# Reassigning PSUM banks in the attention and output loop: scores, PV, the Fourier output matmul and the norm sums, with deferred squares

A Trainium2 kernel in Tile, reviewed for correctness before it was run.

## The reference

~~~python
import jax, jax.numpy as jnp
from jax import lax
import numpy as np
D_MODEL = 1024
BATCH = 1
SEQ = 256
DEPTH = 1
DEC_BATCH = 1
DEC_SEQ = 2048
PAST_LEN = 128
GRID_W = 64
WIN_ROWS = 8
WIN_COLS = 16
NA_HEADS = 8
NA_HEAD_DIM = D_MODEL // 16
NA_WIDTH = NA_HEADS * NA_HEAD_DIM
F_GROUPS = 8
F_GROUP_DIM = D_MODEL // 16
F_WIDTH = F_GROUPS * F_GROUP_DIM
MIX_WIDTH = NA_WIDTH + F_WIDTH
IN_WIDTH = 4 * NA_WIDTH + 2 * F_WIDTH
Q_BLOCK_COLS = 16
N_COL_BLOCKS = GRID_W // Q_BLOCK_COLS
K_SLAB_COLS = 2 * Q_BLOCK_COLS
RMS_EPS = 1e-6
NEG_INF = -1e30
kernel_name = 'hybrid_na_fourier_encoder'
def rms_norm(x, g):
    xf = x.astype(jnp.float32)
    inv = lax.rsqrt(jnp.mean(xf * xf, axis=-1, keepdims=True) + RMS_EPS)
    return (xf * inv * g.astype(jnp.float32)).astype(x.dtype)
def _column_geometry():
    q_cols = np.arange(GRID_W).reshape(N_COL_BLOCKS, Q_BLOCK_COLS)
    win_start = np.clip(q_cols - WIN_COLS // 2, 0, GRID_W - WIN_COLS)
    slab_start = np.clip(np.arange(N_COL_BLOCKS) * Q_BLOCK_COLS - WIN_COLS // 2,
                         0, GRID_W - K_SLAB_COLS)
    slab_cols = slab_start[:, None] + np.arange(K_SLAB_COLS)[None, :]
    kc = slab_cols[:, None, :]
    valid = (kc >= win_start[:, :, None]) & (kc < win_start[:, :, None] + WIN_COLS)
    col_off = np.clip(kc - q_cols[:, :, None] + WIN_COLS - 1, 0, 2 * WIN_COLS - 2)
    return slab_cols, valid, col_off
def neighbourhood_attention(q, k, v, rpb):
    b, s, _ = q.shape
    rows = s // GRID_W
    kr = min(WIN_ROWS, rows)
    slab_cols, valid, col_off = _column_geometry()
    to_grid = lambda t: t.reshape(b, rows, GRID_W, NA_HEADS, NA_HEAD_DIM)
    qg, kg, vg = to_grid(q), to_grid(k), to_grid(v)
    bias_table = rpb.astype(jnp.float32)
    scale = NA_HEAD_DIM ** -0.5
    def one_row(r):
        rs = jnp.clip(r - kr // 2, 0, rows - kr)
        q_row = lax.dynamic_index_in_dim(qg, r, axis=1, keepdims=False)
        q_blk = q_row.reshape(b, N_COL_BLOCKS, Q_BLOCK_COLS, NA_HEADS, NA_HEAD_DIM)
        k_slab = lax.dynamic_slice_in_dim(kg, rs, kr, axis=1)[:, :, slab_cols]
        v_slab = lax.dynamic_slice_in_dim(vg, rs, kr, axis=1)[:, :, slab_cols]
        logits = jnp.einsum('bjqhd,bijkhd->bhjqik', q_blk, k_slab).astype(jnp.float32) * scale
        row_off = rs + jnp.arange(kr) - r + WIN_ROWS - 1
        bias = bias_table[:, row_off[None, None, :, None], col_off[:, :, None, :]]
        logits = jnp.where(valid[:, :, None, :], logits + bias, NEG_INF)
        shp = logits.shape
        p = jax.nn.softmax(logits.reshape(shp[:4] + (kr * K_SLAB_COLS,)), axis=-1).reshape(shp)
        out = jnp.einsum('bhjqik,bijkhd->bjqhd', p.astype(v.dtype), v_slab)
        return out.reshape(b, GRID_W, NA_WIDTH)
    out = lax.map(one_row, jnp.arange(rows))
    return jnp.swapaxes(out, 0, 1).reshape(b, s, NA_WIDTH)
def fourier_mix(u, w_f, b_f):
    b, s, _ = u.shape
    ug = u.astype(jnp.float32).reshape(b, s, F_GROUPS, F_GROUP_DIM)
    spec = jnp.fft.fft2(ug, axes=(1, 3), norm='ortho')
    mixed = spec.real.reshape(b, s, F_WIDTH).astype(u.dtype)
    return mixed @ w_f + b_f
def encoder_layer(x, w_in, rpb, w_fourier, b_fourier, g_pre, g_na, g_f, w_out, g_post):
    h = rms_norm(x, g_pre)
    proj = h @ w_in
    q, k, v, z_a, u_f, z_f = jnp.split(
        proj, [NA_WIDTH, 2 * NA_WIDTH, 3 * NA_WIDTH, 4 * NA_WIDTH, 4 * NA_WIDTH + F_WIDTH], axis=-1)
    y_a = neighbourhood_attention(q, k, v, rpb)
    y_f = fourier_mix(u_f, w_fourier, b_fourier)
    mixed = jnp.concatenate([rms_norm(y_a, g_na) * jax.nn.silu(z_a),
                             rms_norm(y_f, g_f) * jax.nn.silu(z_f)], axis=-1)
    out = mixed @ w_out
    return x + rms_norm(out, g_post)
def setup_inputs(seed: int = 0) -> dict:
    key = jax.random.key(seed)
    ks = jax.random.split(key, 12)
    f32 = jnp.float32
    nrm = lambda k, shp: jax.random.normal(k, shp, f32)
    return {
        'x_prompt': nrm(ks[0], (BATCH, SEQ, D_MODEL)),
        'x_sample': nrm(ks[1], (DEC_BATCH, DEC_SEQ, D_MODEL)),
        'w_in': nrm(ks[2], (DEPTH, D_MODEL, IN_WIDTH)) * D_MODEL ** -0.5,
        'rpb': nrm(ks[3], (DEPTH, NA_HEADS, 2 * WIN_ROWS - 1, 2 * WIN_COLS - 1)) * 0.5,
        'w_fourier': nrm(ks[4], (DEPTH, F_WIDTH, F_WIDTH)) * F_WIDTH ** -0.5,
        'b_fourier': nrm(ks[5], (DEPTH, F_WIDTH)) * 0.01,
        'g_pre': 1.0 + 0.1 * nrm(ks[6], (DEPTH, D_MODEL)),
        'g_na': 1.0 + 0.1 * nrm(ks[7], (DEPTH, NA_WIDTH)),
        'g_f': 1.0 + 0.1 * nrm(ks[8], (DEPTH, F_WIDTH)),
        'w_out': nrm(ks[9], (DEPTH, MIX_WIDTH, D_MODEL)) * MIX_WIDTH ** -0.5,
        'g_post': 1.0 + 0.1 * nrm(ks[10], (DEPTH, D_MODEL)),
    }
def reference(x_prompt, x_sample, w_in, rpb, w_fourier, b_fourier, g_pre, g_na, g_f, w_out, g_post):
    y_prompt = x_prompt
    y_sample = x_sample
    for l in range(DEPTH):
        y_prompt = encoder_layer(y_prompt, w_in[l], rpb[l], w_fourier[l], b_fourier[l],
                                 g_pre[l], g_na[l], g_f[l], w_out[l], g_post[l])
        y_sample = encoder_layer(y_sample, w_in[l], rpb[l], w_fourier[l], b_fourier[l],
                                 g_pre[l], g_na[l], g_f[l], w_out[l], g_post[l])
    return (y_prompt, y_sample)
_drawn_inputs = setup_inputs
def setup_inputs(seed=0):
    import zlib
    import numpy as np
    out = dict(_drawn_inputs(seed))
    spreads = {}
    factors = {'b_fourier': 7.811}
    for name, (base, spread) in spreads.items():
        noise = np.random.default_rng([zlib.crc32(name.encode()), seed]).standard_normal(out[name].shape)
        drawn = base * np.exp(spread * noise) if base else spread * noise
        out[name] = __import__('jax').numpy.asarray(drawn.astype(out[name].dtype))
    for name, factor in factors.items():
        out[name] = (out[name] * factor).astype(out[name].dtype)
    return out
~~~

## The kernel before

This version passed the check below.

Parts that the change does not touch are left out, as marked.

~~~python
from collections import deque
from contextlib import ExitStack
import numpy as np
import concourse.bacc as bacc
import concourse.bass as bass
import concourse.tile as tile
from concourse import mybir
from concourse.bass_utils import run_bass_kernel_spmd
F32 = mybir.dt.float32
F32R = mybir.dt.float32r
AF = mybir.ActivationFunctionType
ALU = mybir.AluOpType
PSUM = bass.MemoryType.PSUM
DRAM = bass.MemoryType.DRAM
TP, TS = 256, 2048
T = TP + TS
D = 1024
KC = 8
NA = 512
EPS = 1e-6
BIG = 1e30
NCOL = 1168
NG = 13
NK = 16
BP = (3, 5)
WP = (7, 9, 11)
HALF = ((0, 28), (4, 8), (12, 16), (20, 24))
KW = (24, 32, 32, 24)
KC0 = (0, 8, 24, 40)
KP0 = (0, 8, 24, 32)
ORD = ((0, 1, 2, 3, 4, 5, 6, 7, 8, 9, 10), (8, 9, 10, 0, 1, 2, 3, 4, 5, 6, 7))
YB = 2
NS = 2
PB = 2
WB = 2
SQ = 288
VB = 6
ZB = 4
MAN = {mybir.EngineType.Activation, mybir.EngineType.DVE, mybir.EngineType.Pool, mybir.EngineType.SP}
# ... lines 40 to 163 left out
def build(tc, A, O):
# ... lines 165 to 167 left out
    cst = es.enter_context(tc.tile_pool(name="cst", bufs=1))
    dr = es.enter_context(tc.tile_pool(name="dr", bufs=1, space=DRAM))
    qD = dr.tile([4, 128, T], F32, name="qD")
    kD = dr.tile([4, 128, T], F32, name="kD")
    vD = [dr.tile([32, w, 512], F32, name="vD%d" % i) for i, w in enumerate(KW)]
    vP = dr.tile([4, 4, 32, 512], F32, name="vP")
    zD = dr.tile([2, 512, T], F32, name="zD")
    ZD = dr.tile([128, 16, 512], F32, name="ZD")
    uD = dr.tile([TP, 512], F32, name="uD")
    vN, uN = [dr.tile([2, 32, 32, 512], F32, name=n) for n in ("vN", "uN")]
    sD = dr.tile([5, 128, 4, 512], F32, name="sD")
    xD = dr.tile([7, 128, 4, 512], F32, name="xD")
    oD = dr.tile([T, D], F32, name="oD")
    yD = dr.tile([2, 4, 128, T], F32, name="yD")
    woD = dr.tile([2, 2, 4, 128, D], F32, name="woD")
    tD = dr.tile([4, 128, 2, 1520], F32, name="tD")
    ident = cst.tile([128, 128], F32, name="ident")
    ones = cst.tile([128, 1], F32, name="ones")
    nc.vector.memset(ones, 1.0)
    epst = cst.tile([128, 1], F32, name="epst")
    nc.vector.memset(epst, EPS)
    gpre = cst.tile([128, KC], F32, name="gpre")
    gmix = cst.tile([128, KC], F32, name="gmix")
    bfs = cst.tile([128, 4], F32, name="bfs")
    invt = cst.tile([128, 18], F32, name="invt")
    invf = cst.tile([128, 18], F32, name="invf")
    inva = cst.tile([128, 18], F32, name="inva")
    dnyq = cst.tile([128, 2], F32, name="dnyq")
    cm = cst.tile([128, 80], F32, name="cm")[:, :64].rearrange("p (b x) -> p b x", b=2)
    pf = ExitStack()
    gp = es.enter_context(tc.tile_pool(name="gp", bufs=NG))
    ph = ExitStack()
    hp = ph.enter_context(tc.tile_pool(name="hp", bufs=1))
    st = ph.enter_context(tc.tile_pool(name="st", bufs=2))
    ps = es.enter_context(tc.tile_pool(name="ps", bufs=3, space=PSUM))
    mmc = [0]
    def mmt(n):
        x = mmc[0] % 5 > 2
        mmc[0] += 1
        return ps.tile([128, n], F32, tag="t" if x else "a", name="mm", bufs=2 if x else 3)
    onesq = hp.tile([128, 128], F32, name="onesq")
    csm = hp.tile([128, 80], F32, name="csm")
    rmask = hp.tile([128, 16], F32, name="rmask")
    ssq = hp.tile([128, 32], F32, name="ssq")
    nc.gpsimd.memset(onesq, 1.0)
    def gt(shape, dtype, name):
        return gp.tile(shape, dtype, tag="g", name=name)
    def load(shape, src, name):
        t = gt(shape, F32, name)
        nc.sync.dma_start(t, src)
        return t
    US = [128, 2, 512]
    BS = [128, KC, 128]
    W = {"v": [], "u": []}
    wt = []
    wn = [0]
    def k8(dtype, name, shape=(128, 4, 512)):
        return hp.tile(list(shape), dtype, tag="k8", name=name, bufs=NK)
    def chunk():
# ... lines 227 to 229 left out
        return wt[-1][:, (wn[0] - 1) % 4]
    def split_w(m, src, ks=range(2)):
        for k in ks:
            h, l = chunk(), chunk()
# ... lines 234 to 245 left out
    PL = [(None, b) for b in range(2)] + [(s, b) for s in range(NS) for b in range(2)]
# ... lines 247 to 251 left out
    def xload(c):
        xs[c] = load(BS, xsrc(c), "xr")
    def x_split(c, ks=slice(0, 8), cast=nc.scalar.copy):
        if c not in xh:
            xh[c] = gt(BS, F32R, "xh"), gt(BS, F32R, "xl")
# ... lines 257 to 269 left out
    def row_scales(c0, n):
        t, y, s = [st.tile([128, 8], F32, tag="r" + x, name="r" + x, bufs=1)[:, :n] for x in "tys"]
# ... lines 272 to 290 left out
    def spread_group(sg):
        ivp[sg] = [ps.tile([128, 512], F32, tag="b", name="iv", bufs=2) for b in range(2)]
        for b in range(2):
            spread(ivp[sg][b], 2 + 8 * sg + 4 * b, 4)
    def p_mm(m, c, kps):
        if (m, c) not in acc:
            acc[m, c] = ps.tile([128, 512], F32, tag="b", name="mm", bufs=2) if (m, c) == ("u", 2) else mmt(512)
# ... lines 298 to 300 left out
    def vu_out(m, c):
        s, b = PL[c]
        o = st.tile([128, 512], F32, tag="f", name=m + "o", bufs=3)
# ... lines 304 to 318 left out
    VC = ((0, 0, 0, 24, 0), (1, 0, 8, 24, 0), (1, 1, 0, 8, 24), (2, 0, 24, 8, 0), (2, 1, 0, 24, 8), (3, 1, 8, 24, 0))
# ... lines 320 to 323 left out
    def u_load(n2):
        t = uu_[n2] = hp.tile([128, 2, 512], F32R, tag="vw", name="ut", bufs=3)
# ... lines 326 to 331 left out
    def u_stage1(n2):
        t = uu_.pop(n2)
        pz = ps.tile([128, 512], F32, tag="b", name="pz", bufs=2)
        mm3(nc, pz, f1h, f1l, t[:, 0], t[:, 1], True, True)
        z = st.tile([128, 512], F32, tag="f", name="z", bufs=3)
# ... lines 337 to 390 left out
    RV, RU = [], []
# ... lines 392 to 408 left out
    def op_split(j):
        r = op_[j][1]
        h = op_[j][0] = [gt(US, F32R, "vh"), hp.tile([128, 2, 512], F32R, tag="vw", name="vh", bufs=3)]
# ... lines 412 to 421 left out
    def et(name):
        return st.tile([128, 512], F32, tag="e", name=name, bufs=6)
    def vu(sg, S, hooks):
# ... lines 425 to 431 left out
        for i, (j, s) in enumerate(seq):
# ... lines 433 to 453 left out
            else:
                o = st.tile([128, 512], F32, tag="f", name="vuo", bufs=3)
# ... lines 456 to 462 left out
    ASRC = ((0, 0), (0, 1), 1, 0, (1, 0), (1, 1), (0, 1))
# ... lines 464 to 517 left out
    hot = ps.tile([128, 128], F32, tag="c", name="hot", bufs=1)
    for i in range(9):
        nc.tensor.matmul(hot, onesq, onesq, start=True, stop=True)
    warm = cst.tile([128, 1], F32, name="warm")
    f1 = st.tile([128, 128], F32, name="f1", bufs=1)
    f1h = st.tile([128, 128], F32R, name="f1h", bufs=1)
    f1l = st.tile([128, 128], F32R, name="f1l", bufs=1)
# ... lines 525 to 611 left out
    for c in range(3, 6):
# ... lines 613 to 640 left out
        if c == 3:
            ivt = ps.tile([128, 256], F32, tag="c", name="ivt", bufs=1)
# ... lines 643 to 645 left out
    for b in range(16):
# ... lines 647 to 670 left out
        o = st.tile([128, 256], F32, tag="f", name="f", bufs=3)
# ... lines 672 to 718 left out
    for i in range(16):
# ... lines 720 to 734 left out
        o = [st.tile([128, 1024], F32, tag="f", name="f", bufs=3) for x in range(2)]
        uu = {}
        def e_(name):
            uu[name] = st.tile([128, 512], F32, tag="e", name=name, bufs=6)
            return uu[name]
        def dst(f, b):
            if kind % 2 == 0:
                return o[f].rearrange("p (x b c) -> p b x c", b=2, c=32)[:, b]
            if kind == 1:
                return o[f][:, 512 * b:512 * b + 512]
            return o[f].rearrange("p (y b x c) -> p y x b c", y=2, b=2, c=16)[:, b]
        def src(a):
            if kind % 2 == 0:
                return a.rearrange("p (x c) -> p x c", c=32)
# ... lines 749 to 851 left out
    kp = es.enter_context(tc.tile_pool(name="kp", bufs=2, side="right"))
    tp = es.enter_context(tc.tile_pool(name="tp", bufs=1, side="right"))
    tp.tile([128, 72], F32, name="pad")
    jl = es.enter_context(tc.tile_pool(name="jl", bufs=3, side="right"))
    pq_ = ExitStack()
    sqp = pq_.enter_context(tc.tile_pool(name="sqp", bufs=1, side="right"))
    sqs = sqp.tile([128, T], F32, name="sqs")
    ab = pf.enter_context(tc.tile_pool(name="ab", bufs=1))
    ptb = [ps.tile([128, 512], F32, tag="t", name="ptb", bufs=2) for i in range(2)]
# ... lines 861 to 863 left out
    sm = pg.enter_context(tc.tile_pool(name="smF", bufs=1))
    f256 = sm.tile([128, 2, 258], F32, name="f256")
    nc.sync.dma_start(f256, A["f256"])
    up = sm.tile([128, 2, 512], F32, name="up")
    nc.sync.dma_start(up, uD.rearrange("(t p) c -> p t c", p=128))
    zgs.append(load_z(3))
    cs2 = sm.tile([128, 2, 64], F32, name="cs2")
    nc.sync.dma_start(cs2, A["cs"])
    c32 = sm.tile([128, 4, 96], F32, name="c32")
    nc.sync.dma_start(c32, A["c32"])
    wf = sm.tile([128, 4, 512], F32, name="wf")
    nc.sync.dma_start(wf, A["wf"])
    AB = []
    for m in range(2):
        AB.append([ab.tile([128, 2, 1280], F32R, name=f"ab{x}{m}") for x in "hl"])
    a32 = ab.tile([96, NCOL], F32R, name="a32")
    AC = [[x[:, c % 2] for x in AB[c // 2]] for c in range(4)]
    def split_ps(dh, dl, src, vec=False):
        nc.vector.tensor_copy(dh, src) if vec else nc.scalar.copy(dh, src)
        nc.vector.tensor_tensor(out=dl, in0=src, in1=dh.bitcast(F32), op=ALU.subtract)
    def dft(p, c, pairs):
        sts = [(p[32 * r:32 * r + 32], slice(256, 512, 8)) for r in range(3)] if c == 4 else \
            [(p, slice(c * 128, c * 128 + 128))]
        for out, cols in sts:
            for x, (z, d) in enumerate(pairs):
                nc.tensor.matmul(out, z[:, cols], d, start=x == 0, stop=x == len(pairs) - 1)
    def split_ab(gq, c, view, p):
        if c < 4:
            split_ps(view(AC[c][0]), view(AC[c][1]), p, gq == 0 and c < 3)
# ... lines 893 to 896 left out
    def stage2(gq, zg, c):
# ... lines 898 to 900 left out
        p = ps.tile([np_, 4, 64], F32, tag="c" if x else "b", name="pab", bufs=1 if x else 2)
# ... lines 902 to 905 left out
        if gq == 0:
            p = ps.tile([np_, 1], F32, tag="a", name="pny")
            dft(p, c, [(zg[0], dnyq[:, m:m + 1])])
            split_ab(gq, c, lambda a: a[:, 1024:1025], p)
        if gq == 2:
            p = ps.tile([np_, 129], F32, tag="a", name="pup")
            dft(p, c, [(up[:, t], f256[:, t, 129 * m:129 * m + 129]) for t in range(2)])
            split_ab(gq, c, lambda a: a[:, 1025:1154], p)
    PQ = []
    w32 = ab.tile([96, 512], F32R, name="w32")
    def pq(m, c):
        if c == 0:
            PQ.append([gt([128, 2, 512], F32R, "pq" + x) for x in "hl"])
        p = ps.tile([128, 512], F32, tag="a", name="ppq")
# ... lines 920 to 922 left out
    def pq32():
        p = ps.tile([96, 512], F32, tag="a", name="ppq")
# ... lines 925 to 935 left out
    def load_k(pr):
        k = KK[pr] = kp.tile([128, T], F32, tag="kh", name="kk")
        for x in range(2):
            ts = slice(x * (T // 2), (x + 1) * (T // 2))
            nc.sync.dma_start(k[:, ts], kD[pr, :, ts])
    KK = {}
    TB = {}
    def load_t(pr, kind):
        t = TB[pr, kind] = tp.tile([128, 2400], F32, tag="tb", name="tb", bufs=2)
# ... lines 945 to 949 left out
    def mask_p(pr):
        v = TB[pr, 0][:, :512].rearrange("p (b x c) -> p b x c", b=2, c=32)
        nc.gpsimd.tensor_tensor(out=v, in0=cm.unsqueeze(2).to_broadcast([128, 2, 8, 32]), in1=v, op=ALU.subtract)
    def group(pr, i):
        if i == 0:
            return dict(pr=pr, R=None, ts=slice(0, TP), nr=4, kw=(32, 32))
        R, hc = divmod(i - 1, 2)
        return dict(pr=pr, R=R, hc=hc, ts=slice(TP + 512 * R, TP + 512 * R + 512), nr=11 if R else 8,
                    kw=KW[2 * hc:2 * hc + 2])
    def halves(g):
        a, b = HALF[g["R"]]
        return [(0, 256, a)] if b == a + 4 and b % 16 else [(0, 128, a), (128, 128, b)]
    def prep(g):
        pr = g["pr"]
        ql = g["q"] = jl.tile([128, 256], F32, tag="q", name="q", bufs=4)
        if g["R"] is None:
            nc.sync.dma_start(ql, qD[pr, :, :TP])
            return
# ... lines 968 to 971 left out
    VU = {}
    def unit(g, u):
        v = VU[g["hc"], u] = jl.tile([128, 2, 2, 128], F32, tag="v", name="v", bufs=VB)
        for b, w in enumerate(g["kw"]):
            n = 4 * w
            nc.sync.dma_start(v[:n, b], vD[2 * g["hc"] + b][8 * u:8 * u + 8, :, g["pr"] * 128:g["pr"] * 128 + 128]
                              .rearrange("(j r) c e -> (r c) j e", j=2))
    def prep_v(g):
        cs = slice(g["pr"] * 128, g["pr"] * 128 + 128)
        R = g["R"]
        za = g["za"] = jl.tile([128, 256], F32, tag="za", name="za", bufs=ZB)
        if R is None:
            v = jl.tile([128, 2, 2, 128], F32, tag="v", name="v", bufs=VB)
            nc.sync.dma_start(v.rearrange("p b x e -> p (b x) e"), vP.rearrange("k r c e -> (r c) k e")[:, :, cs])
            nc.sync.dma_start(za, zD[1, cs, :TP])
            g["ch"] = [[((0, 128),) * 2]] * 2
            g["pp"] = [(0, x, 128, v, x, True, True) for x in range(2)]
            g["pp"] = [g["pp"]] * 2
            return
# ... lines 991 to 993 left out
        for w in g["kw"]:
            n, m = 4 * w, 3 * w
            if R:
                A, B = VU[g["hc"], R - 1], VU[g["hc"], R]
                g["ch"].append([((0, n), (0, m)), ((n, n), (m, n)), ((2 * n, m), (m + n, n))])
                g["pp"].append([(1, None, n, A, 1, True, False), (2, 0, m, B, 0, False, False),
                                (2, 1, n, B, 0, False, False), (0, 0, n, A, 0, False, False),
                                (0, 1, m, B, 1, False, True)])
            else:
                g["ch"].append([((0, n),) * 2, ((n, n),) * 2])
                g["pp"].append([(j, x, n, VU[g["hc"], 3 * x], j, j == 0, j == 1) for x in range(2) for j in range(2)])
        for x, n, r in halves(g):
            t0 = TP + 1024 * (r // 16) + 512 * g["hc"] + 32 * (r % 16)
            nc.sync.dma_start(za[:, x:x + n], zD[1, cs, t0:t0 + n])
    def scores(g):
        nr = g["nr"]
        kk = KK[g["pr"]].rearrange("p (r c) -> p r c", c=64)
        if "w" in g:
            sp = [ps.tile([128, 352], F32, tag="c", name="s", bufs=1), *ptb,
                  ps.tile([128, 352], F32, tag="a", name="s", bufs=3)]
        else:
            sp = [ps.tile([128, 352], F32, tag="c" if x == 3 else "a", name="s", bufs=1 if x == 3 else 3)
                  for x in range(4)]
        R = g["R"]
        for b, w in enumerate(g["kw"]):
            if R is None:
                seq = [(y, 0, 4, 0, KP0[2 * b + y]) for y in range(2)]
            else:
# ... lines 1022 to 1024 left out
            for y, k, n, j, c0 in seq:
                for h in range(2):
                    hs = slice(64 * h, 64 * h + 64)
                    nc.tensor.matmul(sp[2 * b + h][64 * y:64 * y + 64, j * w:(j + n) * w],
                                     g["q"][hs, 128 * b + 64 * y:128 * b + 64 * y + 64],
                                     kk[hs, k:k + n, c0:c0 + w], start=True, stop=True)
        g["s"] = sp
        if "w" in g:
            return
        wide = [w == 32 and (g["R"] is not None or b) for b, w in enumerate(g["kw"])]
        g["w"] = [jp.tile([128, 2, 352 if x else 264], F32, tag="ww" if x else "wn", name="w", bufs=WB) for x in wide]
        g["m"] = [jp.tile([128, 8], F32, tag="m", name="m", bufs=4) for b in range(2)]
    def rows(a, w):
        return a.rearrange("p (i x) -> p i x", x=w)
    def bias_max(g, b, h):
        nr, w = g["nr"], g["kw"][b]
        n = nr * w
        if g["R"] is None:
            tv = rows(TB[g["pr"], 0][:, (2 * b + h) * n:(2 * b + h) * n + n], w)
        else:
# ... lines 1045 to 1052 left out
    def soft(g, b):
        m = g["m"][b]
        nc.vector.reciprocal(m[:, 4:6], m[:, 2:4])
        for h in range(2):
            w = g["w"][b][:, h, :g["nr"] * g["kw"][b]]
            nc.gpsimd.tensor_scalar(w, w, m[:, 4 + h:5 + h], 1.0, ALU.mult, ALU.mult)
    G = [group(pr, i) for pr in range(4) for i in range(9)]
    sc = kp.tile([128, T], F32, tag="kl", name="sc", bufs=1)
# ... lines 1061 to 1066 left out
    load_t(0, 1)
    wo1 = [[gt([128, 2, 512], F32R, "wo1") for c in range(4)] for n in range(2)]
    for n in range(2):
        for c in range(4):
            nc.sync.dma_start(wo1[n][c].bitcast(F32),
                              woD[1, :, c, :, n * 512:n * 512 + 512].rearrange("x p d -> p x d"))
    prep(G[2])
    prep(G[3])
    pg = ExitStack()
    sm = pg.enter_context(tc.tile_pool(name="smY", bufs=2))
    sqy = pq_.enter_context(tc.tile_pool(name="sqy", bufs=1, side="right"))
    y0 = sqy.tile([128, 2, 4, 128], F32, name="y0")
    for t, (g, x) in enumerate(zip(G, (0, 512))):
        g["w"] = []
        for w in g["kw"]:
            n = 2 * g["nr"] * w
            g["w"].append(sc[:, x:x + n].rearrange("p (h x) -> p h x", h=2))
            x += n
        g["m"] = [sqy.tile([128, 8], F32, name="m%d%d" % (t, b)) for b in range(2)]
    def y_mm(e, ti):
        n = 386 if ti == 2 else 384
        cs = slice(384 * ti, 384 * ti + n)
        p1 = ps.tile([128, 512], F32, tag="a", name="py1")
        p2 = ps.tile([128, 512], F32, tag="b", name="py2", bufs=2)
        es_ = slice(e * 128, e * 128 + 128)
        for m, p in ((0, p1), (1, p2)):
            for c in range(2):
                mm3(nc, p[:, :n], PQ[m][0][:, c, es_], PQ[m][1][:, c, es_],
                    AB[m][0][:, c, cs], AB[m][1][:, c, cs], c == 0, m == 1 and c == 1)
            if m == (e == 0 and ti == 2):
                nc.tensor.matmul(p1[:, :n], w32[:, es_], a32[:, cs], start=False, stop=True)
        return p1, p2, n
    def y_out(e, ti, p1, p2, n, f=None):
        t1 = sm.tile([128, 386], F32, tag="t1", name="t1", bufs=3)
        nc.scalar.activation(t1[:, :n], p1[:, :n], AF.Identity, bias=bfs[:, e:e + 1])
        if f:
            f()
        def comb(out, sl, op, view=None):
            a, b = t1[:, sl], p2[:, sl]
            if view is not None:
# ... lines 1107 to 1143 left out
    for e in range(4):
        Y = sqy.tile([128, T], F32, tag="Y", name="Y", bufs=2)
        if e < 3:
# ... lines 1147 to 1156 left out
            for i in range(T // SQ if e < 2 else 1):
# ... lines 1158 to 1160 left out
                elif e == 2:
                    sq = sm.tile([128, SQ], F32, tag="sqf", name="sqf", bufs=2)
                    nc.scalar.activation(sq[:, :TP], Y[:, :TP], AF.Square)
                    nc.gpsimd.tensor_tensor(out=sqs[:, :TP], in0=sqs[:, :TP], in1=sq[:, :TP], op=ALU.add)
                else:
                    sq = sm.tile([128, SQ], F32, tag="sqf", name="sqf", bufs=2)
# ... lines 1167 to 1171 left out
        scores(G[0])
        first_soft(G[0], lambda: y_out(e, 2, *py))
        py = y_mm(e, 0)
        y0h = gt([128, 2, 4, 128], F32R, "y0h")
        y0h = [y0h[:, 0], y0h[:, 1]]
        nc.vector.tensor_tensor(out=y0[:, 0, 3], in0=Y[:, :128], in1=y0[:, 1, 3], op=ALU.mult)
        sq = sm.tile([128, SQ], F32, tag="sqf", name="sqf", bufs=2)
        y_out(e, 0, *py, lambda: (nc.scalar.copy(y0h[0], y0[:, 0]),
                                  nc.scalar.activation(sq[:, :TP], Y[:, :TP], AF.Square)))
        nc.vector.tensor_tensor(out=y0h[1], in0=y0[:, 0], in1=y0h[0].bitcast(F32), op=ALU.subtract)
        soft(G[0], 0)
# ... lines 1183 to 1187 left out
        first_soft(G[1])
        nc.vector.tensor_tensor(out=sqs[:, :TP], in0=sqs[:, :TP], in1=sq[:, :TP], op=ALU.add)
        soft(G[1], 0)
        y_out(e, 1, *py)
# ... lines 1192 to 1194 left out
    jp = pt.enter_context(tc.tile_pool(name="jp", bufs=2))
    sm = pt.enter_context(tc.tile_pool(name="smA", bufs=2))
    ysq = sm.tile([128, T + 64], F32, name="ysq", bufs=1)
    gpb = sm.tile([128, D], F32, name="gpb", bufs=1)
    V = nc.vector
    def rsq_ops(dst, ssum, n, scale):
        l, y, s, t = [sm.tile([128, n], F32, tag="d%s%d" % (x, n), name="d" + x, bufs=1) for x in "lyst"]
# ... lines 1202 to 1204 left out
        def second():
            V.tensor_tensor(out=t, in0=y, in1=y, op=ALU.mult)
            V.tensor_tensor(out=t, in0=t, in1=s, op=ALU.mult)
            V.scalar_tensor_tensor(out=dst, in0=t, scalar=1.5, in1=y, op0=ALU.add, op1=ALU.mult)
        later.append(second)
    later = []
    def run_later():
        while later:
            later.pop(0)()
    ftiles = [{"t": t, "half": 1} for t in range(18)]
    atiles = [{"t": t, "half": 0, "i": i} for i, t in enumerate((0, 1, 2, 3, 16, 17, *range(4, 16)))]
    def ys_load(d):
        t, half = d["t"], d["half"]
        ts = slice(t * 128, t * 128 + 128)
        d["raw"] = sm.tile([128, 4, 128], F32, tag="yr", name="yr", bufs=3)
        nc.sync.dma_start(d["raw"], yD[half, :, :, ts].rearrange("c p t -> p c t"))
        if half:
            d["z"] = sm.tile([128, 4, 128], F32, tag="yz", name="yz", bufs=1)
            nc.sync.dma_start(d["z"], zD[0, :, ts].rearrange("(c p) t -> p c t", p=128))
    def ys_mul(d):
        if d["half"]:
            nc.gpsimd.tensor_tensor(out=d["raw"], in0=d["raw"], in1=d["z"], op=ALU.mult)
    def y_parts(d):
        d["h"] = sm.tile([128, 4, 128], F32R, tag="yh", name="yh", bufs=3)
        d["l"] = sm.tile([128, 4, 128], F32R, tag="yl", name="yl")
    def y_hi(d):
        if "h" not in d:
            d["h"] = sm.tile([128, 4, 128], F32R, tag="yh", name="yh", bufs=3)
        nc.scalar.copy(d["h"], d["raw"])
    def y_lo(d):
        if "l" not in d:
            d["l"] = sm.tile([128, 4, 128], F32R, tag="yl", name="yl")
        V.tensor_tensor(out=d["l"], in0=d["raw"], in1=d["h"].bitcast(F32), op=ALU.subtract)
    def ys_split(d):
        y_hi(d)
        y_lo(d)
    def out_mm(d, n, js, p, w):
        for j in js:
            c, x = divmod(j, 3)
            nc.tensor.matmul(p, (d["l"] if x == 2 else d["h"])[:, c], w(n, int(x == 1), c), start=j == 0, stop=j == 11)
    def of_load(d):
        d["of"] = gt([128, D], F32, "of")
        nc.sync.dma_start(d["of"], oD[d["t"] * 128:d["t"] * 128 + 128, :])
    def xt_load(d):
        d["xt"] = gt([128, D], F32, "xt")
        nc.sync.dma_start(d["xt"], A["xn"][d["t"] * 128:d["t"] * 128 + 128, :])
    def f_mm(d, n):
        d["p", n] = ptb[n]
        out_mm(d, n, range(12), ptb[n], lambda n, x, c: wo1[n][c][:, x])
    def a_mm(d, n):
        x = n or d is atiles[0]
        p = ps.tile([128, 512], F32, tag="a" if x else "b", name="po", bufs=3 if x else 2)
        d["p", n] = p
        out_mm(d, n, range(12), p, lambda n, x, c: WO[x][:, c, n * 512:n * 512 + 512])
    def f_evac(d, n):
        t, p = d["t"], d.pop(("p", n))
        if n == 0:
            d["o"] = gt([128, D], F32, "ofs")
        o = d["o"]
        ns = slice(n * 512, n * 512 + 512)
        if n:
            nc.scalar.activation(o[:, ns], p, AF.Copy, scale=invf[:, t:t + 1])
            nc.sync.dma_start(oD[t * 128:t * 128 + 128, :], o)
        else:
            V.tensor_scalar(o[:, ns], p, invf[:, t:t + 1], None, ALU.mult)
    def f_norm(ts):
        p = ps.tile([128, 18], F32, tag="a", name="pfn", bufs=3)
        for t in ts:
            nc.tensor.matmul(p[:, t:t + 1], sqs[:, t * 128:t * 128 + 128], ones, start=True, stop=True)
        ts = slice(ts[0], ts[-1] + 1)
        rsq_ops(invf[:, ts], p[:, ts], ts.stop - ts.start, 1.0 / 512)
    def a_norm(ds):
        p = ps.tile([128, 128], F32, tag="a", name="pna", bufs=3)
        for j, d in enumerate(ds):
            nc.tensor.matmul(p[:, j:j + 1], ysq[:, d["i"] * 128:d["i"] * 128 + 128], ones, start=True, stop=True)
        n = len(ds)
        rsq_ops(inva[:, ds[0]["i"]:ds[0]["i"] + n], p[:, :n], n, 1.0 / 512)
    def transp(g, short):
        g["pt"] = []
        for b, ch in enumerate(g["ch"]):
            m = len(ch)
            z = ch[0][0][1]
            o = jp.tile([128, 2, 384], F32, tag="pt", name="pt", bufs=PB)
            for j, c in enumerate(ch):
                for h in range(2):
                    for y, (c0, nk) in enumerate(c):
                        ys, x = slice(64 * y, 64 * y + 64), 64 * (h * m + j)
                        nc.tensor.transpose(ptb[2 * b + y][:nk, x:x + 64], g["w"][b][ys, h, c0:c0 + nk], ident[ys, ys])
            ov = o.rearrange("p h (j y x) -> p y h j x", y=2, x=64)
            for y, copy in ((0, nc.scalar.copy), (1, nc.scalar.copy if b and short else V.tensor_copy)):
                copy(ov[:z, y, :, :m], ptb[2 * b + y][:z, :128 * m].rearrange("p (h j x) -> p h j x", h=2, x=64))
            g["pt"].append(o)
    yt = {}
    def pv(g, short):
        pr, R = g["pr"], g["R"]
        p = ps.tile([128, 2, 128], F32, tag="a" if short else "c", name="pv", bufs=3 if short else 1)
        for b, pp in enumerate(g["pp"]):
            for j, y, nk, v, x, first, last in pp:
                o = slice(0, 128) if y is None else slice(64 * y, 64 * y + 64)
                for h in range(2):
                    hs = slice(64 * h, 64 * h + 64)
                    nc.tensor.matmul(p[hs, b, o], v[:nk, b, x, hs], g["pt"][b][:nk, h, j * 128 + o.start:j * 128 + o.stop],
                                     start=first, stop=last)
        ts = g["ts"]
        if R is None:
            hc = 0
            za = g["za"].rearrange("p (b r x c) -> p b x r c", b=2, x=2, c=16)
            view = lambda a: a.rearrange("p (r b x c) -> p b x r c", b=2, x=2, c=16)
            cut = lambda a: a.rearrange("p b (x r c) -> p b x r c", x=2, c=16)
            cuts = lambda a: [a[:, b] for b in range(2)]
        else:
            cuts = lambda a: [a]
            hc = g["hc"]
            za = g["za"].rearrange("p (r b c) -> p b r c", b=2, c=16)
            view = lambda a: a.rearrange("p (r x b c) -> p x b r c", x=2, b=2, c=16)[:, hc]
            cut = lambda a: a.rearrange("p b (r c) -> p b r c", c=16)
        p4 = cut(p)
        both = lambda f, *a: [f(*x) for x in zip(*(cuts(y) for y in a))]
        if hc == 0:
            yt[0] = jp.tile([128, 512], F32, tag="y", name="y", bufs=YB)
        y = yt[0][:, :ts.stop - ts.start]
        both(lambda o, i, z: V.tensor_tensor(out=o, in0=i, in1=z, op=ALU.mult), view(y), p4, za)
        if pr == 0:
            both(lambda o, i: nc.scalar.activation(o, i, AF.Square), view(ysq[:, ts]), p4)
        else:
            sq = jp.tile([128, 256], F32, tag="sqa", name="sqa", bufs=2)
            s4 = cut(sq.rearrange("p (b x) -> p b x", b=2))
            nc.scalar.activation(sq, p.rearrange("p b x -> p (b x)"), AF.Square)
            both(lambda o, i: nc.gpsimd.tensor_tensor(out=o, in0=o, in1=i, op=ALU.add), view(ysq[:, ts]), s4)
        if R is None or hc:
            if R == 0:
                for x, r in enumerate(HALF[0]):
                    nc.sync.dma_start(yD[0, pr, :, TP + 64 * r:TP + 64 * r + 256], y[:, 256 * x:256 * x + 256])
            else:
                t0 = 0 if R is None else TP + 64 * HALF[R][0]
                nc.sync.dma_start(yD[0, pr, :, t0:t0 + y.shape[1]], y)
    WO = []
    NT = {4: range(2, 4), 8: range(4, 8), 10: range(8, 13), 12: range(13, 18)}
    YSQ = {2: [(Y2, 256, 512), (Y, 256, 512), (Y2, 512, 1024)], 4: [(Y2, 1024, 1664), (Y, 512, 1110)],
           6: [(Y2, 1664, 2304), (Y, 1110, 1708)], 8: [(Y, 1708, 2304)]}
    ftiles[0]["h"], ftiles[0]["l"] = y0h
    y_parts(ftiles[1])
    ftiles[1]["raw"], ftiles[1]["z"] = y0[:, 0], y0[:, 1]
    nc.sync.dma_start(yD[1, 3, :, TP:], Y[:, TP:])
    f_mm(ftiles[0], 0)
    f_norm(range(2))
    ys_mul(ftiles[1])
    ptb += [ps.tile([128, 512], F32, tag="b", name="ptb", bufs=2) for x in range(2)]
    for x in range(2, 4):
        V.memset(ptb[x], 0.0)
    run_later()
    f_evac(ftiles[0], 0)
    f_mm(ftiles[0], 1)
    ys_split(ftiles[1])
    f_evac(ftiles[0], 1)
    ys_load(ftiles[2])
    prep_v(G[2])
    prep(G[4])
    prep(G[5])
    for k in range(2, len(G) + 2):
        pr, i = divmod(k, 9)
        g, p, f = G[k] if k < len(G) else None, G[k - 1] if k <= len(G) else None, G[k - 2]
        if pr < 3:
            if i == 3:
                load_k(pr + 1)
            if i == 5:
                load_t(pr + 1, 0)
        if 0 < pr < 4 and i == 0:
            load_t(pr, 1)
        if k == 9:
            nc.sync.dma_start(gpb, pbc(A["gpost"]))
        if k == 23:
            wp = pt.enter_context(tc.tile_pool(name="wp", bufs=1, side="right"))
            WO.extend(wp.tile([128, 4, D], F32R, name="w0%d" % x) for x in range(2))
        if 24 <= k < 32:
            y = k - 24
            nc.sync.dma_start(WO[y % 2][:, y // 2].bitcast(F32), woD[0, y % 2, y // 2])
        x = k // 2
        transp(f, k % 2)
        if k % 2:
            if g:
                scores(g)
# ... lines 1387 to 1391 left out
            else:
                a_mm(atiles[0], 1)
        else:
            if k > 2:
# ... lines 1396 to 1398 left out
            if g:
# ... lines 1400 to 1408 left out
                if x < 17:
                    ys_mul(ftiles[x + 1])
                if x < 16:
                    ys_load(ftiles[x + 2])
                f_mm(ftiles[x], 0)
            else:
                soft(p, 1)
                a_mm(atiles[0], 0)
            if k in NT:
                f_norm(NT[k])
            if k in (32, 34, 36):
                a_norm(atiles[{32: slice(6), 34: slice(6, 10), 36: slice(10, 14)}[k]])
            if g:
                f_mm(ftiles[x], 1)
                soft(g, 0)
            run_later()
            if g:
                f_evac(ftiles[x], 0)
                soft(g, 1)
            for v, x0, x1 in YSQ.get(k, []):
                nc.scalar.activation(v[:, x0:x1], v[:, x0:x1], AF.Square)
                V.tensor_tensor(out=sqs[:, x0:x1], in0=sqs[:, x0:x1], in1=v[:, x0:x1], op=ALU.add)
            if x < 17:
                ys_split(ftiles[x + 1])
            elif x == 17:
                ys_split(atiles[0])
            if g:
                f_evac(ftiles[x], 1)
        if pr < 3 and i == 7:
            mask_p(pr + 1)
        pv(f, k % 2)
        if k == 12:
            pq_.close()
        if k + 1 < len(G):
            prep_v(G[k + 1])
        if k + 4 < len(G):
            prep(G[k + 4])
        if k == 28:
            xk = [kp.tile([128, T], F32, tag=x, name="xk", bufs=n) for x, n in (("kh", 2), ("kl", 1))]
        if 32 <= k < 36:
            x, d = k - 32, atiles[k - 32]
            d["xt"] = xk[x // 2][:, x % 2 * D:x % 2 * D + D]
            nc.sync.dma_start(d["xt"], A["xn"][d["t"] * 128:d["t"] * 128 + 128, :])
        if k == 32:
            ys_load(atiles[0])
        if k in (34, 35):
            ys_load(atiles[k - 33])
            of_load(atiles[k - 34])
        if k == 36:
            ys_split(atiles[1])
    def evac(d, p, ns, q):
        of, sa = d["of"], d["sa"]
        V.scalar_tensor_tensor(out=of[:, ns], in0=p, scalar=inva[:, d["i"]:d["i"] + 1], in1=of[:, ns],
                               op0=ALU.mult, op1=ALU.add)
        jk = sm.tile([128, 512], F32, tag="jk", name="jk", bufs=1)
        nc.scalar.activation(jk[:, :ns.stop - ns.start], of[:, ns], AF.Square, accum_out=sa[:, q:q + 1])
    def a_evac(d, n):
        if n == 0:
            d["sa"] = sm.tile([128, 6], F32, tag="sa", name="sa")
        evac(d, d.pop(("p", n)), slice(n * 512, n * 512 + 512), n)
    def part_sum(sa):
        V.tensor_scalar(sa[:, 2:3], sa[:, 0:1], 1.0 / D, EPS, ALU.mult, ALU.add)
        V.tensor_scalar(sa[:, 4:5], sa[:, 2:3], -0.5, None, ALU.mult)
    def guess(d, q=1):
        sa = d["sa"]
        r = d["r"] = sm.tile([128, 4], F32, tag="sr", name="sr")
# ... lines 1475 to 1482 left out
    def residual(d, n):
        of, xt, s = d["of"], d["xt"], d["r"][:, 0:1]
        ns = slice(n * 512, n * 512 + 512)
        if "og" in d:
            V.scalar_tensor_tensor(out=xt[:, ns], in0=d["og"][:, ns], scalar=s, in1=xt[:, ns], op0=ALU.mult,
                                   op1=ALU.add)
        else:
            V.scalar_tensor_tensor(out=of[:, ns], in0=ptb[n], scalar=s, in1=of[:, ns], op0=ALU.mult, op1=ALU.mult)
            nc.gpsimd.tensor_tensor(out=xt[:, ns], in0=of[:, ns], in1=xt[:, ns], op=ALU.add)
        nc.sync.dma_start(O["yo"][d["t"] * 128:d["t"] * 128 + 128, ns], xt[:, ns])
    def last_tile(d, b):
        og = d["og"] = gt([128, D], F32, "og")
        nc.gpsimd.tensor_tensor(out=og[:, :512], in0=d["of"][:, :512], in1=gpb[:, :512], op=ALU.mult)
        for q, ns in enumerate((slice(512, 896), slice(896, 1024))):
            p = ps.tile([128, 384], F32, tag="a", name="pl", bufs=3)[:, :ns.stop - ns.start]
            for j in range(12):
                c, x = divmod(j, 3)
                nc.tensor.matmul(p, (d["l"] if x == 2 else d["h"])[:, c], WO[x == 1][:, c, ns], start=j == 0,
                                 stop=j == 11)
            if q == 0:
                factor(b)
                residual(b, 0)
            evac(d, p, ns, 1 + 2 * q)
        residual(b, 1)
        sa = d["sa"]
        V.tensor_scalar(sa[:, 0:1], sa[:, 0:1], sa[:, 1:2], None, ALU.add)
        part_sum(sa)
        guess(d, 3)
        V.tensor_tensor(out=og[:, 512:], in0=ptb[1], in1=d["of"][:, 512:], op=ALU.mult)
        factor(d, 3)
        for n in range(2):
            residual(d, n)
    for j, d in enumerate(atiles):
        if j + 3 < 18:
            ys_load(atiles[j + 3])
        for x in range(2, 5) if j == 0 else (j + 4,):
            if x < 18:
                of_load(atiles[x])
                if x > 3:
                    xt_load(atiles[x])
        if j:
            a_mm(d, 0)
        if j == 1:
            a_norm(atiles[14:])
            run_later()
        a_evac(d, 0)
        if j + 2 < 18:
            y_hi(atiles[j + 2])
        if j == 0:
            for n in range(2):
                nc.scalar.copy(ptb[n], gpb[:, n * 512:n * 512 + 512])
        if j == 17:
            last_tile(d, atiles[16])
            break
        if j:
# ... lines 1538 to 1549 left out
def kernel(**inputs):
    arrays = {**layout({k: np.asarray(v) for k, v in inputs.items()}), **constants()}
    nc = bacc.Bacc("TRN2", target_bir_lowering=False, num_devices=1, dynamic_dma_scratch_size=1024)
    A = {k: nc.dram_tensor(k, v.shape, mybir.dt.from_np(v.dtype), kind="ExternalInput").ap()
         for k, v in arrays.items()}
    O = {"yo": nc.dram_tensor("yo", (T, D), F32, kind="ExternalOutput").ap()}
# ... lines 1556 to 1561 left out
~~~

## The change

The change rearranges the eight PSUM banks of the main loop so that score tiles, PV and the Fourier output product stop competing for the same slots. Scores borrow `ptb[0]`, PV always owns tag `c`, and the Fourier output product moves to `ptb[2]` and `ptb[3]`. The squares of the PV result run one trip later, behind the next transposes. The column sums for the norms are split into two 64-row halves in separate banks and added on VectorE, and they are issued after PV with an adjusted schedule.

~~~diff
--- before.py
+++ after.py
@@ -1011,10 +1011,9 @@
         if "w" in g:
             sp = [ps.tile([128, 352], F32, tag="c", name="s", bufs=1), *ptb,
                   ps.tile([128, 352], F32, tag="a", name="s", bufs=3)]
         else:
-            sp = [ps.tile([128, 352], F32, tag="c" if x == 3 else "a", name="s", bufs=1 if x == 3 else 3)
-                  for x in range(4)]
+            sp = [ptb[0] if x == 2 else ps.tile([128, 352], F32, tag="a", name="s", bufs=3) for x in range(4)]
         R = g["R"]
         for b, w in enumerate(g["kw"]):
             if R is None:
                 seq = [(y, 0, 4, 0, KP0[2 * b + y]) for y in range(2)]
@@ -1248,10 +1247,10 @@
     def xt_load(d):
         d["xt"] = gt([128, D], F32, "xt")
         nc.sync.dma_start(d["xt"], A["xn"][d["t"] * 128:d["t"] * 128 + 128, :])
     def f_mm(d, n):
-        d["p", n] = ptb[n]
-        out_mm(d, n, range(12), ptb[n], lambda n, x, c: wo1[n][c][:, x])
+        p = d["p", n] = ptb[n if d is ftiles[0] else 2 + n]
+        out_mm(d, n, range(12), p, lambda n, x, c: wo1[n][c][:, x])
     def a_mm(d, n):
         x = n or d is atiles[0]
         p = ps.tile([128, 512], F32, tag="a" if x else "b", name="po", bufs=3 if x else 2)
         d["p", n] = p
@@ -1266,21 +1265,25 @@
             nc.scalar.activation(o[:, ns], p, AF.Copy, scale=invf[:, t:t + 1])
             nc.sync.dma_start(oD[t * 128:t * 128 + 128, :], o)
         else:
             V.tensor_scalar(o[:, ns], p, invf[:, t:t + 1], None, ALU.mult)
+    def norm(src, cs, dst):
+        n = len(cs)
+        p = [ps.tile([128, 8], F32, tag="a", name="pn", bufs=3) for y in range(2)]
+        for j, c in enumerate(cs):
+            for y in range(2):
+                ys = slice(64 * y, 64 * y + 64)
+                nc.tensor.matmul(p[y][:, j:j + 1], src[ys, c * 128:c * 128 + 128], ones[ys], start=True, stop=True)
+        s = sm.tile([128, 8], F32, tag="ns", name="ns", bufs=1)[:, :n]
+        V.tensor_copy(s, p[0][:, :n])
+        V.tensor_tensor(out=s, in0=s, in1=p[1][:, :n], op=ALU.add)
+        rsq_ops(dst, s, n, 1.0 / 512)
     def f_norm(ts):
-        p = ps.tile([128, 18], F32, tag="a", name="pfn", bufs=3)
-        for t in ts:
-            nc.tensor.matmul(p[:, t:t + 1], sqs[:, t * 128:t * 128 + 128], ones, start=True, stop=True)
-        ts = slice(ts[0], ts[-1] + 1)
-        rsq_ops(invf[:, ts], p[:, ts], ts.stop - ts.start, 1.0 / 512)
+        norm(sqs, ts, invf[:, ts[0]:ts[-1] + 1])
     def a_norm(ds):
-        p = ps.tile([128, 128], F32, tag="a", name="pna", bufs=3)
-        for j, d in enumerate(ds):
-            nc.tensor.matmul(p[:, j:j + 1], ysq[:, d["i"] * 128:d["i"] * 128 + 128], ones, start=True, stop=True)
-        n = len(ds)
-        rsq_ops(inva[:, ds[0]["i"]:ds[0]["i"] + n], p[:, :n], n, 1.0 / 512)
-    def transp(g, short):
+        i = ds[0]["i"]
+        norm(ysq, range(i, i + len(ds)), inva[:, i:i + len(ds)])
+    def transp(g):
         g["pt"] = []
         for b, ch in enumerate(g["ch"]):
             m = len(ch)
             z = ch[0][0][1]
@@ -1290,15 +1293,19 @@
                     for y, (c0, nk) in enumerate(c):
                         ys, x = slice(64 * y, 64 * y + 64), 64 * (h * m + j)
                         nc.tensor.transpose(ptb[2 * b + y][:nk, x:x + 64], g["w"][b][ys, h, c0:c0 + nk], ident[ys, ys])
             ov = o.rearrange("p h (j y x) -> p y h j x", y=2, x=64)
-            for y, copy in ((0, nc.scalar.copy), (1, nc.scalar.copy if b and short else V.tensor_copy)):
+            for y, copy in ((0, nc.scalar.copy), (1, V.tensor_copy)):
                 copy(ov[:z, y, :, :m], ptb[2 * b + y][:z, :128 * m].rearrange("p (h j x) -> p h j x", h=2, x=64))
             g["pt"].append(o)
     yt = {}
-    def pv(g, short):
+    pending = []
+    def run_squares():
+        while pending:
+            pending.pop()()
+    def pv(g):
         pr, R = g["pr"], g["R"]
-        p = ps.tile([128, 2, 128], F32, tag="a" if short else "c", name="pv", bufs=3 if short else 1)
+        p = ps.tile([128, 2, 128], F32, tag="c", name="pv", bufs=1)
         for b, pp in enumerate(g["pp"]):
             for j, y, nk, v, x, first, last in pp:
                 o = slice(0, 128) if y is None else slice(64 * y, 64 * y + 64)
                 for h in range(2):
@@ -1323,24 +1330,26 @@
         if hc == 0:
             yt[0] = jp.tile([128, 512], F32, tag="y", name="y", bufs=YB)
         y = yt[0][:, :ts.stop - ts.start]
         both(lambda o, i, z: V.tensor_tensor(out=o, in0=i, in1=z, op=ALU.mult), view(y), p4, za)
-        if pr == 0:
-            both(lambda o, i: nc.scalar.activation(o, i, AF.Square), view(ysq[:, ts]), p4)
-        else:
-            sq = jp.tile([128, 256], F32, tag="sqa", name="sqa", bufs=2)
-            s4 = cut(sq.rearrange("p (b x) -> p b x", b=2))
-            nc.scalar.activation(sq, p.rearrange("p b x -> p (b x)"), AF.Square)
-            both(lambda o, i: nc.gpsimd.tensor_tensor(out=o, in0=o, in1=i, op=ALU.add), view(ysq[:, ts]), s4)
+        def squares():
+            if pr == 0:
+                both(lambda o, i: nc.scalar.activation(o, i, AF.Square), view(ysq[:, ts]), p4)
+            else:
+                sq = jp.tile([128, 256], F32, tag="sqa", name="sqa", bufs=2)
+                s4 = cut(sq.rearrange("p (b x) -> p b x", b=2))
+                nc.scalar.activation(sq, p.rearrange("p b x -> p (b x)"), AF.Square)
+                both(lambda o, i: nc.gpsimd.tensor_tensor(out=o, in0=o, in1=i, op=ALU.add), view(ysq[:, ts]), s4)
+        pending.append(squares)
         if R is None or hc:
             if R == 0:
                 for x, r in enumerate(HALF[0]):
                     nc.sync.dma_start(yD[0, pr, :, TP + 64 * r:TP + 64 * r + 256], y[:, 256 * x:256 * x + 256])
             else:
                 t0 = 0 if R is None else TP + 64 * HALF[R][0]
                 nc.sync.dma_start(yD[0, pr, :, t0:t0 + y.shape[1]], y)
     WO = []
-    NT = {4: range(2, 4), 8: range(4, 8), 10: range(8, 13), 12: range(13, 18)}
+    NT = {2: range(2, 4), 6: range(4, 8), 8: range(8, 13), 10: range(13, 18)}
     YSQ = {2: [(Y2, 256, 512), (Y, 256, 512), (Y2, 512, 1024)], 4: [(Y2, 1024, 1664), (Y, 512, 1110)],
            6: [(Y2, 1664, 2304), (Y, 1110, 1708)], 8: [(Y, 1708, 2304)]}
     ftiles[0]["h"], ftiles[0]["l"] = y0h
     y_parts(ftiles[1])
@@ -1379,9 +1388,10 @@
         if 24 <= k < 32:
             y = k - 24
             nc.sync.dma_start(WO[y % 2][:, y // 2].bitcast(F32), woD[0, y % 2, y // 2])
         x = k // 2
-        transp(f, k % 2)
+        transp(f)
+        run_squares()
         if k % 2:
             if g:
                 scores(g)
                 for b in range(2):
@@ -1413,16 +1423,11 @@
                 f_mm(ftiles[x], 0)
             else:
                 soft(p, 1)
                 a_mm(atiles[0], 0)
-            if k in NT:
-                f_norm(NT[k])
-            if k in (32, 34, 36):
-                a_norm(atiles[{32: slice(6), 34: slice(6, 10), 36: slice(10, 14)}[k]])
             if g:
                 f_mm(ftiles[x], 1)
                 soft(g, 0)
-            run_later()
             if g:
                 f_evac(ftiles[x], 0)
                 soft(g, 1)
             for v, x0, x1 in YSQ.get(k, []):
@@ -1435,9 +1440,14 @@
             if g:
                 f_evac(ftiles[x], 1)
         if pr < 3 and i == 7:
             mask_p(pr + 1)
-        pv(f, k % 2)
+        pv(f)
+        run_later()
+        if k in NT:
+            f_norm(NT[k])
+        if k in (32, 34, 36):
+            a_norm(atiles[{32: slice(6), 34: slice(6, 10), 36: slice(10, 14)}[k]])
         if k == 12:
             pq_.close()
         if k + 1 < len(G):
             prep_v(G[k + 1])
@@ -1455,8 +1465,9 @@
             ys_load(atiles[k - 33])
             of_load(atiles[k - 34])
         if k == 36:
             ys_split(atiles[1])
+    run_squares()
     def evac(d, p, ns, q):
         of, sa = d["of"], d["sa"]
         V.scalar_tensor_tensor(out=of[:, ns], in0=p, scalar=inva[:, d["i"]:d["i"] + 1], in1=of[:, ns],
                                op0=ALU.mult, op1=ALU.add)
~~~

## The check

The check is the build for the chip, then a run in the instruction-level simulator with its race detector on. The run must end, and the outputs must be finite and agree with the reference within bounds. The ways it can end:

A. it passes
B. a data race: two accesses to the same memory (SBUF, PSUM or DRAM) that nothing orders, a PSUM bank conflict among them
C. a semaphore race: a wait that different increments can meet, or an increment or clear that is not ordered with a wait and can change what the wait sees
D. deadlock or hang: instructions wait on each other for ever, whether the build finds the cycle, the simulator stops, or the run times out
E. NaN or inf turns up in an output or on the way
F. wrong values: finite, but they differ from the reference by more than the check allows
G. a read of memory that was never written or still holds another tile's data, or an access out of bounds
H. the build refuses the kernel: no space, an operand or instruction that the hardware rules do not allow, or a check of the builder such as low-precision accumulation
I. the chip stops the program with an error

## The review, before the run

**PSUM slots.** The tags are `a` 3, `b` 2, `c` 1 and `t` 2, which makes eight banks. In the loop `ptb` pins both `t` and both `b` slots.
- Scores now take three `a` slots plus `ptb[0]`.
- `norm` takes two `a` slots, which its copy and add release.
- PV takes `c`.

The worst case for `a` is k=36. `a_mm(atiles[0], 0)` holds one slot and `a_norm` needs two, so three of three are used. At k=37 the second `a_mm` slot follows the release of the norm pair. At j=1 at most one old product can remain beside the two norm tiles. Program order therefore always finds a free slot, and no cycle is visible.

**`c` with deferred squares.** `squares` reads the PV tile one trip later. `run_squares()` precedes the next `pv(f)`, so the single slot is free by then. Each call of `pv` makes its own closure, so `pr`, `hc`, `view` and `p4` are not shared. The last closure runs in the `run_squares()` after the loop.

**`ptb[0]`.** The order is: `transp` writes it and copies it out, scores write it, `bias_max` reads it, and the next `transp` writes it. `f_mm` no longer writes it in the loop. This needs the `bias_max` of a group that reads it to precede the next trip's `transp`. In even trips `soft(g, 0)` and `soft(g, 1)` run in the same trip. In odd trips the code after `scores(g)` is `for b in range(2):`, whose body is not shown. This is the place that deserves the least trust. A 512-wide tile as a score target already occurs in the `"w" in g` path.

**`ptb[2]`, `ptb[3]`.** The order is: transposes, copies, `f_mm`, `f_evac` in the same even trip, then the next `transp`. Tile orders these through the tile itself. The 12-matmul group begins with `start=j == 0`, so earlier written-bits do not matter.

**Uninitialised reads.** The copies read `[:z]` rows that some transposes leave alone. `ptb[0]` and `ptb[1]` are still fully written by `f_mm(ftiles[0], n)`. The other two are memset. PV uses only `[:nk]`. `norm` reads only the `[:n]` columns it wrote, and n is at most 6 of 8.

**Row tiles.** The Trainium skill's PSUM page says different row tiles may not write one bank and quadrant at once. `norm` sends each half to its own bank. Score index 2 is b=1, h=0, which is row tile 0, the same as the transposes into `ptb[0]`. A 64-row by 128-column fp32 operation at partition 64 already occurs in `transp`.

**Norm schedule.** `sqs` against the new `NT`:
- Tiles 2–3 need columns 256–512, squared at k=2. The norm is later in k=2, its second step is at k=3, and the first use is at k=4.
- Tiles 4–7 are complete at k=4, normed at k=6, finished at k=7 and used from k=8.
- Tiles 8–12 are complete at k=6 and normed at k=8.
- Tiles 13–17 are complete at k=8 and normed at k=10, before `pq_.close()` at k=12.

`ysq` at k=32 needs G[29], whose PV was at k=31 and whose squares run early in k=32. The trips k=34 and k=36 work the same way. Tiles 14–17 need G[35], which the final `run_squares()` covers.

**Scratch reuse.** `second` does not read `ssum`, so `ns` with one buffer is safe. The `d..` tags of equal n are reused only after the earlier `second`: n=5 at k=8 finishes at k=9, before k=10.

**Operand rules and space.** `norm` copies `p[0]` to SBUF before adding `p[1]`, so no VectorE instruction has two PSUM inputs. `ns` costs 32 bytes per partition. The visible pools of this phase sum to roughly 207 KiB, and the first phase visibly uses more.

**Numerics.** Two fp32 half sums replace one sum, so only rounding changes.

Chances: A 87%, B 2%, C 1%, D 3%, E 1%, F 2%, G 1%, H 3%, I 0%.

Forecast: A

## The result

The version passed the check. It also gave the right result on a Trainium2 chip.

## Which parts matter

Each of these was run through the same check:

- the change without its part at lines 1015 to 1253 (from `sp = [ps.tile([128, 352], F32, tag="c" if x == 3 else "a", name="s", b`) of the kernel before: passed the check

## Why

**The one-slot PV bank.** `pv` now always takes `tag="c", name="pv", bufs=1`, and the squares that read that tile run one trip later. `run_squares()` stands directly after `transp(f)`, and `pv(f)` stands much further down the same trip. The last reader of the old PV tile is therefore in the code before the first write of the new one. Each `pv` call makes its own `squares`, so `pr`, `view`, `p4` and `p` are those of the right group.

**The square sums.** `a_norm` at k=32 reads `ysq` columns 0 to 767, whose last contributor is G[29]. Its `pv` is at k=31, because `f` is `G[k - 2]`, and its squares run early in k=32. G[31] for k=34 and G[33] for k=36 have the same margin. G[35] has its `pv` at k=37, the last trip, so only the `run_squares()` after the loop adds its squares, before `a_norm(atiles[14:])`. Without that line the sums for the columns of G[35] would be finite but one head pair short. Calling `a_norm` ahead of `run_squares()` in a trip would lose a group in the same way. Neither slip was run.

**Scores in `ptb[0]`, output product in `ptb[2]` and `ptb[3]`.** Within an even trip `transp` writes and copies out `ptb[2]` and `ptb[3]`. Then `f_mm` writes them, and `f_evac` reads them. Every use goes through the same tile object, so Tile orders them. `d is ftiles[0]` matters: `f_mm(ftiles[0], 0)` comes before `ptb += [`, when `ptb` has two entries. An unconditional `2 + n` would index past the list. The two products of `ftiles[0]` also fill `ptb[0]` and `ptb[1]` completely. The copies in `transp` read `[:z]` rows, some of which a shorter transpose does not write. PV reads only `[:nk]`.

**The `a` slots.** Three score tiles use all three. `norm` needs two, and inside the loop it comes after `pv`. At k=36 one slot holds `a_mm(atiles[0], 0)` and two hold the norm halves, exactly three. One more live `a` tile whose release waited on the norm's result would have left no slot for the norm's second half.

**The norm.** `V.tensor_copy(s, p[0][:, :n])` brings one half to SBUF before `in1=p[1][:, :n]`. The Trainium skill's PSUM page says that a VectorE instruction given two PSUM tensors reads the second as zeros without an error. Adding `p[0]` to `p[1]` directly would have broken that rule (not run). `NT` fits `YSQ`: columns 256 to 511 are squared at k=2, normed later in k=2, finished by `run_later()` at k=3, and first used at k=4. Tiles 13 to 17 are normed at k=10, before `pq_.close()` at k=12.

**What the runs decide.** The change without its score and `f_mm` bank moves also passed. So the PV bank, the deferred squares and the new norm do not need those moves to pass the check. The two moves were taken out together. Scores in `ptb[0]` with `f_mm` still on `ptb[n]`, or the reverse, is not run. The lines that hold `bias_max` are partly left out, so its place ahead of the next `transp` is inferred from the pass and from `soft`. No run shown broke the kernel, so each slip named here is reasoning from the code.

## On a chip

The Trainium skill's PSUM page says that TensorE writes from different row tiles of one tiling mode into one bank and quadrant collide on silicon, and that at one or two columns the sums are silently wrong. Nothing shown says whether the simulator models that. The code keeps the two 64-row halves in separate tiles, `p[y]`, and the reported chip run gave the right result, which supports this version and says nothing of other layouts.

## The review in hindsight

The review was right. What decided it was placing each reader of a reused bank before the next writer in code order: "`run_squares()` precedes the next `pv(f)`, so the single slot is free by then." The second decisive step was counting the trips of the deferred work, G[29] at k=31 against the norm at k=32, and finding the closing `run_squares()` for G[35].

It also counted the `a` slots at k=36 to three of three and checked `NT` against `YSQ` range by range. Both counts agree with the code.

It named the order of `bias_max` against the next `transp` as the place that deserves the least trust. That is where the printed lines stop. The pass supports the order, but no run isolates it.

One small gap: the review did not say why `f_mm` needs the exception for `ftiles[0]`. It noted that those products fill `ptb[0]` and `ptb[1]`, but not that `ptb` has only two entries at the first call.

## What to carry to other kernels

When reads of a single-slot PSUM tile are moved to a later trip, check that they stand before the next write of that slot, and that a final call after the loop runs the last one. Then recount every consumer of the deferred result, trip by trip, because it now arrives one trip later. When banks are reassigned, count the live tiles of each tag at the fullest trip, and check that the pinned tiles exist at each point where they are indexed.
